# A change to a kernel

A Trainium2 kernel in raw Bass. Each change is traced through the code before it is run; then its result is given, and at the end why.

## The inputs

From the reference program:

~~~python
D_MODEL = 1024
BATCH = 1
SEQ = 2048
DEPTH = 2
DEC_BATCH = 8
DEC_SEQ = 4
PAST_LEN = 4096
PAGE_SIZE = 128
HEAD_DIM = 128
H_A = 4
H_B = 4
H_C = 4
H_D = 4
W_A = H_A * HEAD_DIM
W_B = H_B * HEAD_DIM
W_C = H_C * HEAD_DIM
W_D = H_D * HEAD_DIM
CONV_W = 4
CHUNK = 64
Q_BLOCK = 128
D_BRANCHES = ((128, 1), (512, 4), (2048, 16))
D_WIN_MAX = 2048
RET_DECAY_EXP0 = 5.0
ALIBI_MAX_BIAS = 8.0
FORGET_BIAS_INIT = 3.0
EPS = 1e-6
N_EVEN = (DEPTH + 1) // 2
N_ODD = DEPTH // 2
EVEN_SPLITS = (W_A, W_A, W_A, W_A, H_A, H_A, W_B, W_B, W_B, W_B)
ODD_SPLITS = (W_C, W_C, W_C, W_C, H_C, W_D, W_D, W_D, W_D)
EVEN_IN = 4 * W_A + 2 * H_A + 4 * W_B
ODD_IN = 4 * W_C + H_C + 4 * W_D
kernel_name = 'hybrid_deltanet_retention_fox_dilated_step'
F32 = jnp.float32
~~~

The reference program's inputs, by name, type and shape:

~~~text
x_prompt: float32 [1, 2048, 1024]
x_sample: float32 [8, 4, 1024]
cache_fox_k: float32 [320, 1, 128, 4, 128]
cache_fox_v: float32 [320, 1, 128, 4, 128]
cache_fox_logf: float32 [320, 1, 128, 4]
page_table: int32 [8, 32]
cache_win_k: float32 [1, 8, 2048, 4, 128]
cache_win_v: float32 [1, 8, 2048, 4, 128]
state_delta: float32 [1, 8, 4, 128, 128]
state_delta_conv: float32 [1, 8, 3, 1536]
state_ret: float32 [1, 8, 4, 128, 128]
norm_even: float32 [1, 1024]
w_in_even: float32 [1, 1024, 4104]
conv_w: float32 [1, 4, 1536]
a_log: float32 [1, 4]
dt_bias: float32 [1, 4]
a_norm: float32 [1, 128]
b_norm: float32 [1, 512]
w_out_even: float32 [1, 1024, 1024]
norm_odd: float32 [1, 1024]
w_in_odd: float32 [1, 1024, 4100]
c_q_norm: float32 [1, 128]
c_k_norm: float32 [1, 128]
f_bias: float32 [1, 4]
d_q_norm: float32 [1, 128]
d_k_norm: float32 [1, 128]
w_out_odd: float32 [1, 1024, 1024]
~~~

## The kernel

This version passes the check below. Parts that the changes do not touch are left out, as marked.

~~~python
from contextlib import ExitStack
import numpy as np
import concourse.bass as bass
from concourse import mybir
from concourse.alu_op_type import AluOpType as ALU
F32 = mybir.dt.float32
I32 = mybir.dt.int32
ACT = mybir.ActivationFunctionType
X = mybir.AxisListType.X
P = 128
D_MODEL = 1024
KT = D_MODEL // P
T = 2048
TILES = T // P
B = 8
L = 4
TS = B * L
NT = T + TS
CH = 416
NC = NT // CH
H = 4
HD = H * P
G = 4
PAGE = 128
NPG = 32
NPHYS = 320
WBUF = 2048
WT = 7
EPS = 1e-6
BIG = 1e30
SCALE = P ** -0.5
EVEN_OFF = {"A": (0, 512, 1024, 1536), "B": (2056, 2568, 3080, 3592)}
# ... lines 33 to 39 stand in the diff
    lower = i[:, None] > i[None, :]
    c = {
        "ident": np.eye(P), "ones": np.ones((P, P)),
        "not_lower": np.where(lower, 0, BIG), "not_causal": np.where(lower, BIG, 0),
        "diag16": i[:, None] // 16 == i[None, :] // 16,
    }
    for s in (16, 32, 64):
        c[f"under{2 * s}"] = (i[:, None] // (2 * s) == i[None, :] // (2 * s)) & (i[:, None] // s > i[None, :] // s)
# ... lines 48 to 57 left out
    c["s_cols"] = np.broadcast_to((s[None, :] // L == np.arange(B)[:, None]).reshape(1, -1), (P, B * TS))
    c["s_rows"] = pad(s[:, None] // L == np.arange(B)[None, :])
    r = np.arange(4 * H)
    c["head_cols"] = pad((r[:, None] // L == np.arange(HD)[None, :] // P))
# ... lines 62 to 67 left out
    def bias(d, h):
# ... lines 69 to 78 left out
    names, cols, at = {}, [], 0
# ... lines 80 to 89 left out
    for h in range(H):
# ... lines 91 to 95 left out
        ds = s[None, :] - s[:, None]
# ... lines 97 to 113 left out
def clear(nc, sems):
    with nc.Block() as block:
        @block.gpsimd
        def _(pool):
            for s in sems[0::5]:
                pool.sem_clear(s)
        @block.vector
        def _(dve):
            for s in sems[1::5]:
                dve.sem_clear(s)
        @block.scalar
        def _(act):
            for s in sems[2::5]:
                act.sem_clear(s)
        @block.sync
        def _(sp):
            for s in sems[3::5]:
                sp.sem_clear(s)
        @block.tensor
        def _(pe):
            for s in sems[4::5]:
                pe.sem_clear(s)
class Chip:
    pass
def load_tokens(nc, k, io):
    with ExitStack() as c:
        sem = lambda n: c.enter_context(nc.semaphore(n))
        const_loaded, vec_loaded = sem("const_loaded"), sem("vec_loaded")
# ... lines 142 to 147 stand in the diff
        vectors = [(k.g_even, io.norm_even[0].rearrange("(k p) -> p k", p=P)),
                   (k.g_odd, io.norm_odd[0].rearrange("(k p) -> p k", p=P)),
                   (k.b_norm, io.b_norm[0].rearrange("(k p) -> p k", p=P)),
                   (k.vec[:, 0:1], io.a_norm[0].unsqueeze(1)), (k.vec[:, 1:2], io.c_q_norm[0].unsqueeze(1)),
                   (k.vec[:, 2:3], io.c_k_norm[0].unsqueeze(1)), (k.vec[:, 3:4], io.d_q_norm[0].unsqueeze(1)),
                   (k.vec[:, 4:5], io.d_k_norm[0].unsqueeze(1)),
                   (k.small[32:36, 0:1], io.a_log[0].unsqueeze(1)), (k.small[32:36, 1:2], io.dt_bias[0].unsqueeze(1)),
# ... lines 155 to 157 left out
        def _(sp):
            sp.dma_start(k.pack, io.c_pack).then_inc(const_loaded, 16)
            sp.dma_start(conv_rows[0:24, :], io.state_delta_conv[0].rearrange("b r c -> (b r) c")).then_inc(rows_loaded, 16)
            sp.dma_start(conv_rows[24:28, :], io.conv_w[0]).then_inc(rows_loaded, 16)
            for t in range(TILES + 1):
                if t >= 2:
                    sp.wait_ge(x_turned, 2 * (t - 1))
                src = io.x_prompt[0, t * P:(t + 1) * P, :] if t < TILES else io.x_sample.rearrange("b l d -> (b l) d")
                n = P if t < TILES else TS
                sp.dma_start(xrow[0:n, t % 2, :], src).then_inc(x_loaded[t % 2], 16)
# ... lines 168 to 173 stand in the diff
            pe.wait_ge(rows_loaded, 32)
            for j in range(12):
                last = pe.transpose(k.ps[2][:, j * 28:(j + 1) * 28], conv_rows[:, j * P:(j + 1) * P], k.c("ident")[0:28, 0:28])
            last.then_inc(rows_turned, 1)
            for t in range(TILES + 1):
                n = P if t < TILES else TS
                pe.wait_ge(x_loaded[t % 2], 16 * (t // 2 + 1))
                for half, copied in ((0, left_copied), (1, right_copied)):
# ... lines 182 to 187 left out
                    last.then_inc(x_turned, 1)
        @block.vector
        def _(dve):
            dve.wait_ge(rows_turned, 1)
            dve.tensor_copy(k.conv_cols.rearrange("p a b -> p (a b)"), k.ps[2][:, 0:336]).then_inc(rows_copied, 1)
            for t in range(TILES + 1):
                n = P if t < TILES else TS
                dve.wait_ge(x_turned, 2 * t + 1)
                dve.tensor_copy(k.xT[:, 0:4, t * P:t * P + n],
                                k.ps[0].rearrange("p (j n) -> p j n", j=4)[:, :, 0:n]).then_inc(left_copied, 1)
        @block.scalar
        def _(act):
            for t in range(TILES + 1):
                n = P if t < TILES else TS
# ... lines 202 to 208 stand in the diff
        squared, summed, logged, rooted = sem("squared"), sem("summed"), sem("logged"), sem("rooted")
        sq = c.enter_context(nc.sbuf_tensor(f"sq_{layer}", [P, 2, NT], F32))
        block = c.enter_context(nc.Block())
        @block.scalar
        def _(act):
            for j in range(KT):
                if j >= 2:
                    act.wait_ge(summed, j - 1)
                act.activation(sq[:, j % 2, :], k.xT[:, j, :], ACT.Square).then_inc(squared, 1)
            act.wait_ge(summed, KT)
            for n in range(NC):
                act.activation(sq[:, 0, n * CH:(n + 1) * CH], k.ps[n][:, 0:CH], ACT.Ln, bias=k.eps,
                               scale=1.0 / D_MODEL).then_inc(logged, 1)
            act.wait_ge(logged, NC)
            act.activation(k.rstd[:, :], sq[:, 0, :], ACT.Exp, scale=-0.5).then_inc(rooted, 1)
        @block.tensor
        def _(pe):
            for j in range(KT):
                pe.wait_ge(squared, j + 1)
                for n in range(NC):
                    last = pe.matmul(k.ps[n][:, 0:CH], k.c("ones"), sq[:, j % 2, n * CH:(n + 1) * CH],
                                     start=(j == 0), stop=(j == KT - 1))
                last.then_inc(summed, 1)
    clear(nc, [squared, summed, logged, rooted])
def row_gates_even(nc, k, io):
    with ExitStack() as c:
        sem = lambda n: c.enter_context(nc.semaphore(n))
        w_loaded, w_zero, w_scaled = sem("gw_loaded"), sem("gw_zero"), sem("gw_scaled")
        row_ready, row_taken = sem("row_ready"), sem("row_taken")
        a_step, d_step = sem("gate_act"), sem("gate_dve")
        turned, cols_ready, stored = sem("gates_turned"), sem("gate_cols"), sem("g_stored")
# ... lines 240 to 244 left out
        block = c.enter_context(nc.Block())
        HI = slice(32, 36)
        @block.sync
        def _(sp):
            sp.wait_ge(w_zero, 1)
            wv = io.w_in_even[0].rearrange("(k p) c -> p k c", p=P)
            sp.dma_start(w[:, :, 0:4], wv[:, :, 2048:2052]).then_inc(w_loaded, 16)
            sp.dma_start(w[:, :, 32:36], wv[:, :, 2052:2056]).then_inc(w_loaded, 16)
            sp.dma_start(reset[HI, :], io.c_reset.broadcast_to([4, NT])).then_inc(w_loaded, 16)
            sp.wait_ge(d_step, 6)
            sp.dma_start(io.scr_g, rows[HI, :]).then_inc(stored, 16)
            sp.wait_ge(stored, 16)
        @block.vector
        def _(dve):
            dve.memset(w[:, :, :], 0.0).then_inc(w_zero, 1)
            dve.wait_ge(w_loaded, 48)
            dve.tensor_tensor(w[:, :, :], w[:, :, :], repeat(k.g_even, 2, 36), ALU.mult).then_inc(w_scaled, 1)
# ... lines 262 to 266 left out
            dve.tensor_scalar(rows[0:4, :], tmp[0:4, :], 0.5, 0.5, ALU.mult, ALU.add).then_inc(d_step, 1)
            dve.tensor_scalar(tmp2[HI, :], rows[HI, :], k.small[HI, 1:2], 0.0, ALU.add, ALU.max).then_inc(d_step, 1)
            dve.wait_ge(a_step, 4)
            dve.wait_ge(d_step, 2)
            dve.tensor_tensor(tmp2[HI, :], tmp2[HI, :], tmp[HI, :], ALU.add).then_inc(d_step, 1)
# ... lines 272 to 276 left out
            dve.tensor_tensor_scan(rows[HI, :], reset[HI, :], tmp2[HI, :], 0.0, ALU.mult, ALU.add).then_inc(d_step, 1)
# ... lines 278 to 285 left out
        def _(act):
            act.wait_ge(row_taken, NC)
            act.activation(tmp[0:4, :], rows[0:4, :], ACT.Tanh, scale=0.5).then_inc(a_step, 1)
            act.activation(tmp[HI, :], rows[HI, :], ACT.Abs, bias=k.small[HI, 1:2]).then_inc(a_step, 1)
            act.wait_ge(a_step, 2)
            act.activation(tmp[HI, :], tmp[HI, :], ACT.Exp, scale=-1.0).then_inc(a_step, 1)
            act.wait_ge(a_step, 3)
            act.activation(tmp[HI, :], tmp[HI, :], ACT.Ln, bias=k.one[HI, :]).then_inc(a_step, 1)
            act.activation(k.small[HI, 3:4], k.small[HI, 0:1], ACT.Exp).then_inc(a_step, 1)
        @block.tensor
        def _(pe):
            pe.wait_ge(w_scaled, 1)
            for n in range(NC):
                if n >= 2:
                    pe.wait_ge(row_taken, n - 1)
                for j in range(KT):
                    last = pe.matmul(k.ps[n % 2][0:36, 0:CH], w[:, j, :], k.xT[:, j, n * CH:(n + 1) * CH],
                                     start=(j == 0), stop=(j == KT - 1))
                last.then_inc(row_ready, 1)
            pe.wait_ge(d_step, 6)
            for half in range(2):
                pe.matmul(k.ps[2 + half][:, 0:324], k.c("ones"), k.zero[:, 0:324], start=True, stop=True)
                for t in range(9 * half, 17 if half else 9):
                    m = P if t < TILES else TS
                    a = 36 * (t - 9 * half)
# ... lines 311 to 344 stand in the diff
            pe.wait_ge(proj_taken, at - 1)
        for j in range(KT):
            last = pe.matmul(k.ps[at % 2][:, 0:CH], k.w[:, j, m * P:(m + 1) * P],
                             k.xT[:, j, n * CH:(n + 1) * CH], start=(j == 0), stop=(j == KT - 1))
        last.then_inc(proj_ready, 1)
    def vector(dve, at):
        m, n = ORDER[at // NC], at % NC
        dve.wait_ge(proj_ready, at + 1)
        for out, a, b in dst(m, n):
            r = k.rstd[:, n * CH + a:n * CH + b]
# ... lines 355 to 360 left out
    return [w_loaded, w_scaled, proj_ready, proj_taken], next_sync, next_pool, tensor, vector
ORDER = (3, 0, 1, 2)
PROJ = 4 * NC
SUMS = 2
def feature_sums(pe, k, src):
    for n in range(NC):
        last = pe.matmul(k.ps[SUMS + n][:, 0:CH], k.c("ones"), src[:, n * CH:(n + 1) * CH], start=True, stop=True)
    return last
class Order:
    def __init__(self, eng, sem):
        self.eng, self.sem, self.n = eng, sem, 0
    def after(self, ins):
        ins.then_inc(self.sem, 1)
        self.n += 1
        self.eng.wait_ge(self.sem, self.n)
def head_A(nc, k, io, h):
    with ExitStack() as c:
        sbuf = lambda n, s: c.enter_context(nc.sbuf_tensor(n, s, F32))[:]
        sem = lambda n: c.enter_context(nc.semaphore(n))
# ... lines 380 to 382 left out
        Kb, DT, A, N, NTr, N2, N2T, N4 = [grp[:, i, :] for i in range(8)]
# ... lines 384 to 392 left out
        sq = raw[:, 1, 0:NT]
        O = raw[:, 0, 0:NT]
# ... lines 395 to 407 left out
        s = {n: sem(n) for n in names}
        block = c.enter_context(nc.Block())
# ... lines 410 to 413 left out
        def _(sp):
            sp.dma_start(g_row, io.scr_g[bass.ds(h, 1), :].broadcast_to([P, NT])).then_inc(s["g_loaded"], 16)
            sp.wait_ge(s["conv_out"], 1)
            for m in range(3):
                col = bass.ds(h * P + m * HD, P)
                sp.dma_start(io.out_delta_conv_prompt[0, 0, :, col], convr[0:3, m * P:(m + 1) * P]).then_inc(s["out_stored"], 16)
# ... lines 420 to 422 left out
            sp.dma_start(S0, io.state_delta[0, :, bass.ds(h, 1), :, :].rearrange("b o k v -> k (b o) v")).then_inc(s["s_loaded"], 16)
            sp.wait_ge(s["s_kept"], TILES)
            sp.dma_start(io.out_delta_prompt[0, 0, bass.ds(h, 1)].rearrange("o k v -> (o k) v"), S[:, TILES % 2, :]).then_inc(s["out_stored"], 16)
            sp.wait_ge(s["sn_kept"], 1)
            sp.dma_start(io.out_delta_sample[0, :, bass.ds(h, 1), :, :].rearrange("b o k v -> k (b o) v"), S0).then_inc(s["out_stored"], 16)
# ... lines 428 to 430 left out
            sp.dma_start(io.scr_o[bass.ds(h, 1)].rearrange("o p n -> (o p) n"), O).then_inc(s["out_stored"], 16)
            sp.wait_ge(s["out_stored"], 16 * 9)
        @block.gpsimd
        def _(pool):
            p_pool(pool)
        @block.tensor
        def _(pe):
# ... lines 438 to 442 left out
            for at in range(PROJ):
# ... lines 444 to 446 left out
                if at == 13 or at == 18:
                    m = 0 if at == 13 else 1
                    pe.wait_ge(s["sq_done"], m + 1)
                    if m:
                        pe.wait_ge(s["ln_done"], NC)
# ... lines 452 to 475 left out
            for gi, (t0, ng, w) in enumerate(groups):
# ... lines 477 to 493 left out
                def turn(bank, src):
# ... lines 495 to 498 left out
                    last.then_inc(s["rows_turned"], 1)
# ... lines 500 to 738 left out
        def _(act):
            a = Order(act, s["act_order"])
            for b in (h, h + H):
                for dst, src in ((io.out_win_k_sample, io.cache_win_k), (io.out_win_v_sample, io.cache_win_v)):
                    act.dma_start(dst[0, bass.ds(b, 1), 0:WBUF - L].rearrange("b (g r) h d -> (b g) (r h d)", g=28),
                                  src[0, bass.ds(b, 1), L:WBUF].rearrange("b (g r) h d -> (b g) (r h d)", g=28)).then_inc(k.windows_shifted, 16)
            act.wait_ge(w_sems[3], NC)
            act.activation(Q[:, 3, :], Q[:, 3, :], ACT.Silu).then_inc(s["gate_done"], 1)
            for m in range(2):
# ... lines 748 to 750 left out
                act.activation(squares[m], Q[:, m, :], ACT.Square).then_inc(s["sq_done"], 1)
                act.wait_ge(s["ss_done"], m + 1)
                for n in range(NC):
                    act.activation(squares[m][:, n * CH:(n + 1) * CH], k.ps[SUMS + n][:, 0:CH], ACT.Ln, bias=k.eps).then_inc(s["ln_done"], 1)
                act.wait_ge(s["ln_done"], (m + 1) * NC)
                act.activation(squares[m], squares[m], ACT.Exp, scale=-0.5).then_inc(s["root_done"], 1)
                if m == 0:
# ... lines 758 to 760 left out
                    act.activation(hcol[:, 2, :], hcol[:, 1, :], ACT.Exp).then_inc(s["exp_out"], 1)
            act.wait_ge(s["conv_done"], 3)
            act.activation(Q[:, 2, :], Q[:, 2, :], ACT.Silu).then_inc(s["silu_done"], 1)
            for gi, (t0, ng, w) in enumerate(groups):
                act.wait_ge(s["exp_in"], 2 * gi + 1)
                act.activation(X1[0:w, 0:ng * w], X1[0:w, 0:ng * w], ACT.Exp, scale=-1.0).then_inc(s["exp_out"], 1)
                act.wait_ge(s["exp_in"], 2 * gi + 2)
                act.activation(DT[0:w, 0:ng * w], DT[0:w, 0:ng * w], ACT.Exp).then_inc(s["exp_out"], 1)
                act.activation(g_exp[:, 0:ng * w], g_row[:, t0:t0 + ng * w], ACT.Exp).then_inc(s["exp_out"], 1)
# ... lines 770 to 782 left out
            act.activation(sq, sq, ACT.Exp, scale=-0.5).then_inc(s["post_root"], 1)
    clear(nc, w_sems + list(s.values()))
def head_B(nc, k, io, h):
    with ExitStack() as c:
        sbuf = lambda n, s: c.enter_context(nc.sbuf_tensor(n, s, F32))[:]
        sem = lambda n: c.enter_context(nc.semaphore(n))
# ... lines 789 to 793 left out
        sq, O, mean = sbuf("sqB", [P, NT]), sbuf("OB", [P, NT]), k.qd
# ... lines 795 to 802 left out
        s = {n: sem(n) for n in names}
        block = c.enter_context(nc.Block())
        groups = [(g * G * P, G, P) for g in range(TILES // G)] + [(T, 1, TS)]
        @block.sync
        def _(sp):
            sp.dma_start(ret, io.c_ret[bass.ds(h, 1)].rearrange("o p n -> (o p) n")).then_inc(s["ret_loaded"], 16)
            sp.dma_start(R0, io.state_ret[0, :, bass.ds(h, 1), :, :].rearrange("b o k v -> k (b o) v")).then_inc(s["r0_loaded"], 16)
            sp.wait_ge(w_sems[2], 4 * NC)
            p_sync(sp)
            sp.wait_ge(s["r_kept"], TILES)
            sp.dma_start(io.out_ret_prompt[0, 0, bass.ds(h, 1)].rearrange("o k v -> (o k) v"), R[:, TILES % 2, :]).then_inc(s["stored_b"], 16)
            sp.wait_ge(s["rn_kept"], 1)
            sp.dma_start(io.out_ret_sample[0, :, bass.ds(h, 1), :, :].rearrange("b o k v -> k (b o) v"), R0).then_inc(s["stored_b"], 16)
            sp.wait_ge(s["post_b"], 1)
            sp.dma_start(io.scr_o[bass.ds(h + H, 1)].rearrange("o p n -> (o p) n"), O).then_inc(s["stored_b"], 16)
            sp.wait_ge(s["stored_b"], 16 * 3)
        @block.gpsimd
        def _(pool):
            p_pool(pool)
        @block.tensor
        def _(pe):
# ... lines 824 to 870 left out
            feature_sums(pe, k, sq).then_inc(s["var_out"], 1)
        @block.vector
        def _(dve):
# ... lines 874 to 878 left out
            dve.wait_ge(w_sems[3], 2 * NC)
# ... lines 880 to 886 left out
            for gi, (t0, ng, w) in enumerate(groups):
                Ktl, V, PT = [buf[:, gi % 2, i, :] for i in range(3)]
                dve.wait_ge(s["turned_b"], gi + 1)
                if w == P:
# ... lines 891 to 896 left out
                    for i in range(ng):
# ... lines 898 to 901 left out
                        dve.scalar_tensor_tensor(R[:, (tile + 1) % 2, :], R[:, tile % 2, :], ret[:, 257:258], k.ps[tile % 2][:, 0:P],
                                                 ALU.mult, ALU.add).then_inc(s["r_kept"], 1)
# ... lines 904 to 915 left out
            for n in range(NC):
                a, b = n * CH, (n + 1) * CH
                last = dve.scalar_tensor_tensor(O[:, a:b], k.ps[SUMS + n][:, 0:CH], -1.0 / P, O[:, a:b], ALU.mult, ALU.add)
            d.after(last)
            dve.tensor_tensor(sq, O, O, ALU.mult).then_inc(s["var_in"], 1)
            dve.wait_ge(s["root_b"], 1)
            d.after(dve.scalar_tensor_tensor(O, O, bn, sq, ALU.mult, ALU.mult))
# ... lines 923 to 925 left out
        def _(act):
            a = Order(act, s["act_b"])
            act.wait_ge(w_sems[3], NC)
            act.activation(Q[:, 3, :], Q[:, 3, :], ACT.Silu).then_inc(s["gate_b"], 1)
            tile = 0
            for gi, (t0, ng, w) in enumerate(groups):
                for i in range(ng):
                    act.wait_ge(s["o_made"], tile + 1)
                    act.copy(O[:, t0 + i * w:t0 + (i + 1) * w], k.ps[6 + tile % 2][:, 0:w]).then_inc(s["o_kept_b"], 1)
                    tile += 1
            act.wait_ge(s["var_out"], 1)
            for n in range(NC):
                last = act.activation(sq[:, n * CH:(n + 1) * CH], k.ps[SUMS + n][:, 0:CH], ACT.Ln, bias=k.eps, scale=1.0 / P)
            a.after(last)
            act.activation(sq, sq, ACT.Exp, scale=-0.5).then_inc(s["root_b"], 1)
    clear(nc, w_sems + list(s.values()))
def output_projection(nc, k, io, layer):
    with ExitStack() as c:
# ... lines 944 to 982 stand in the diff
        w_loaded, w_scaled = sem("fw_loaded"), sem("fw_scaled")
        row_ready, row_taken = sem("f_row_ready"), sem("f_row_taken")
        a_step, d_step = sem("f_act"), sem("f_dve")
        turned, cols_ready, stored = sem("f_turned"), sem("f_cols"), sem("f_stored")
        w = c.enter_context(nc.sbuf_tensor("fw", [P, KT, 4], F32))
        rows = c.enter_context(nc.sbuf_tensor("frows", [4, NT], F32))
        tmp = c.enter_context(nc.sbuf_tensor("ftmp", [4, NT], F32))
        one = c.enter_context(nc.sbuf_tensor("fones", [4, T], F32))
        block = c.enter_context(nc.Block())
        @block.sync
        def _(sp):
            sp.dma_start(w[:, :, :], io.w_in_odd[0].rearrange("(k p) c -> p k c", p=P)[:, :, 2048:2052]).then_inc(w_loaded, 16)
            sp.wait_ge(d_step, 4)
            sp.dma_start(io.scr_f, tmp[:, 0:T]).then_inc(stored, 16)
            sp.wait_ge(cols_ready, 1)
            sp.dma_start(io.out_fox_logf_prompt[0, 0].rearrange("(t p) h -> p t h", p=P), k.logf_cols[:, 0:TILES, :]).then_inc(stored, 16)
            sp.dma_start(io.out_fox_logf_sample.rearrange("b o l h -> (b o l) h"), k.logf_cols[0:TS, TILES, :]).then_inc(stored, 16)
            sp.wait_ge(stored, 48)
        @block.vector
        def _(dve):
            dve.memset(one[:, :], 1.0)
            dve.wait_ge(w_loaded, 16)
            dve.tensor_tensor(w[:, :, :], w[:, :, :], repeat(k.g_odd, 2, 4), ALU.mult).then_inc(w_scaled, 1)
            for n in range(NC):
# ... lines 1007 to 1010 left out
            dve.tensor_scalar(rows[:, :], rows[:, :], k.small[0:4, 2:3], 0.0, ALU.add, ALU.min).then_inc(d_step, 1)
# ... lines 1012 to 1014 left out
            dve.tensor_tensor_scan(tmp[:, 0:T], one[:, :], rows[:, 0:T], 0.0, ALU.mult, ALU.add).then_inc(d_step, 1)
# ... lines 1016 to 1020 left out
        def _(act):
            act.wait_ge(row_taken, NC)
            act.activation(tmp[:, :], rows[:, :], ACT.Abs, bias=k.small[0:4, 2:3]).then_inc(a_step, 1)
            act.wait_ge(a_step, 1)
            act.activation(tmp[:, :], tmp[:, :], ACT.Exp, scale=-1.0).then_inc(a_step, 1)
            act.wait_ge(a_step, 2)
            act.activation(tmp[:, :], tmp[:, :], ACT.Ln, bias=k.one[0:4, :]).then_inc(a_step, 1)
        @block.tensor
        def _(pe):
            pe.wait_ge(w_scaled, 1)
            for n in range(NC):
                if n >= 2:
                    pe.wait_ge(row_taken, n - 1)
                for j in range(KT):
                    last = pe.matmul(k.ps[n % 2][0:4, 0:CH], w[:, j, :], k.xT[:, j, n * CH:(n + 1) * CH],
                                     start=(j == 0), stop=(j == KT - 1))
                last.then_inc(row_ready, 1)
            pe.wait_ge(d_step, 2)
            pe.matmul(k.ps[2][:, 0:68], k.c("ones"), k.zero[:, 0:68], start=True, stop=True)
            for t in range(TILES + 1):
                m = P if t < TILES else TS
                last = pe.transpose(k.ps[2][0:m, 4 * t:4 * t + 4], rows[:, t * P:t * P + m], k.c("ident")[0:4, 0:4])
            last.then_inc(turned, 1)
    clear(nc, [w_loaded, w_scaled, row_ready, row_taken, a_step, d_step, turned, cols_ready, stored])
def head_attention(nc, k, io, h, branch):
    with ExitStack() as c:
        sbuf = lambda n, s: c.enter_context(nc.sbuf_tensor(f"{n}{branch}", s, F32))[:]
        sem = lambda n: c.enter_context(nc.semaphore(f"{n}_{branch}"))
        fox = branch == "C"
        ktok, vtok = sbuf("ktok", [P, TILES + 1, P]), sbuf("vtok", [P, TILES + 1, P])
        bias = sbuf("bias", [P, T])
# ... lines 1052 to 1056 left out
        sq = sc[:, 0:2, :].rearrange("p a n -> p (a n)")[:, 0:NT]
        O = k.qd
# ... lines 1059 to 1068 left out
        s = {n: sem(n) for n in names}
        block = c.enter_context(nc.Block())
# ... lines 1071 to 1080 left out
        def _(sp):
            src = io.scr_f[bass.ds(h, 1), :].broadcast_to([P, T]) if fox else io.c_window[bass.ds(h, 1)].rearrange("o p n -> (o p) n")
            sp.dma_start(bias, src).then_inc(s["bias_loaded"], 16)
            sp.wait_ge(w_sems[2], 4 * NC)
# ... lines 1085 to 1087 left out
            for dst, ap in ((kout, ktok), (vout, vtok)):
                sp.dma_start(dst[:, bass.ds(h, 1), :].rearrange("(t p) o d -> p t (o d)", p=P), ap[:, 0:TILES, :]).then_inc(s["stored"], 16)
            if fox:
                for dst, ap in ((ks, ktok), (vs, vtok)):
                    sp.dma_start(dst[:, bass.ds(h, 1), :].rearrange("t o d -> t (o d)"), ap[0:TS, TILES, :]).then_inc(s["stored"], 16)
            else:
                for dst, ap in ((io.out_win_k_sample, ktok), (io.out_win_v_sample, vtok)):
                    for b in range(B):
                        sp.dma_start(dst[0, b, WBUF - L:WBUF, bass.ds(h, 1), :].rearrange("l o d -> l (o d)"), ap[b * L:(b + 1) * L, TILES, :]).then_inc(s["stored"], 16)
            sp.wait_ge(s["o_done"], TILES)
            sp.dma_start(io.scr_o[bass.ds(h + (0 if fox else H), 1)].rearrange("o p n -> (o p) n")[:, 0:T], O[:, 0:T]).then_inc(s["stored"], 16)
            sp.wait_ge(s["stored"], 16 * (2 + (2 if fox else 2 * B) + 1))
        @block.gpsimd
        def _(pool):
            p_pool(pool)
        @block.tensor
        def _(pe):
            for at in range(PROJ):
                p_tensor(pe, at)
                if at == 11 or at == 16:
                    m = 0 if at == 11 else 1
                    pe.wait_ge(s["sq_done"], m + 1)
                    if m:
                        pe.wait_ge(s["ln_done"], NC)
# ... lines 1112 to 1263 left out
def sample_new_scores(nc, k, io):
    with ExitStack() as c:
        sem = lambda n: c.enter_context(nc.semaphore(n))
        prefix, dot, negated, centred = sem("new_prefix"), sem("new_dot"), sem("new_negated"), sem("new_centred")
        col = c.enter_context(nc.sbuf_tensor("newcol", [TS, H], F32))[:]
        block = c.enter_context(nc.Block())
        @block.tensor
        def _(pe):
            pe.matmul(k.ps[0][0:TS, 0:H], k.c("s_prefix")[0:TS, :], k.logf_cols[0:TS, TILES, :], start=True, stop=True).then_inc(prefix, 1)
            for f, keep in enumerate((k.foxs, k.wins)):
                for hh in range(H):
                    last = pe.matmul(k.ps[1 + f][0:TS, hh * TS:(hh + 1) * TS], keep[:, 1, hh, :], keep[:, 0, hh, :], start=True, stop=True)
                last.then_inc(dot, 1)
        @block.vector
        def _(dve):
            dve.memset(k.sc_all[:, :, :], -BIG)
            dve.memset(k.qpad[:, :, :, :], 0.0)
            dve.wait_ge(prefix, 1)
            dve.tensor_scalar(col, k.ps[0][0:TS, 0:H], -1.0, None, ALU.mult).then_inc(negated, 1)
            dve.wait_ge(dot, 2)
            dve.wait_ge(negated, 1)
            dve.tensor_tensor(k.snew[:, 0], k.ps[1][0:TS, 0:P].rearrange("p (h t) -> p h t", h=H), repeat(col, 2, TS), ALU.add).then_inc(centred, 1)
            dve.wait_ge(centred, 1)
            dve.tensor_tensor(k.snew[:, 0], k.snew[:, 0], repeat(k.c("s_bias")[0:TS, :], 1, H), ALU.add)
            dve.tensor_tensor(k.snew[:, 1], k.ps[2][0:TS, 0:P].rearrange("p (h t) -> p h t", h=H),
                              k.c("s_window")[0:TS, :].rearrange("p (h t) -> p h t", h=H), ALU.add)
    clear(nc, [prefix, dot, negated, centred])
def sample_attention(nc, k, io, b):
    with ExitStack() as c:
        sbuf = lambda n, s: c.enter_context(nc.sbuf_tensor(n, s, F32))[:]
        sem = lambda n: c.enter_context(nc.semaphore(n))
# ... lines 1295 to 1316 left out
        block = c.enter_context(nc.Block())
# ... lines 1318 to 1334 left out
        def _(sp):
            for p in range(ITEMS):
                if p >= RING:
                    sp.wait_ge(s["k_turned"], p - RING + 1)
                if p < NPG:
                    page = page_of(sp, p)
                    sp.dma_start(kring[:, p % RING, :], kf[bass.ds(page, 1)].rearrange("o t c -> (o t) c")).then_inc(k_loaded[p % RING], 16)
                    sp.dma_start(lfp[p:p + 1, :], lf[bass.ds(page, 1), :]).then_inc(s["lf_loaded"], 16)
                else:
                    sp.dma_start(kring[:, p % RING, :], window_tile(kw, p - NPG)).then_inc(k_loaded[p % RING], 16)
        @block.tensor
        def _(pe):
# ... lines 1347 to 1388 left out
            for p in range(ITEMS):
# ... lines 1390 to 1399 left out
                if p == NPG + 4:
                    pe.wait_ge(s["later_ready"], 1)
                    pe.matmul(k.ps[7][:, 0:P], k.c("later"), lft, start=True, stop=False)
                    pe.matmul(k.ps[7][:, 0:P], k.c("ones"), later, start=False, stop=True).then_inc(s["fbias_made"], 1)
# ... lines 1404 to 1432 left out
        def _(dve):
# ... lines 1434 to 1459 left out
            def sums(f):
                dve.wait_ge(s["exp_done"], f + 1)
                dve.tensor_reduce(sm[:, f, :], pr[:, parts[f], :].rearrange("p n g -> p g n"), X, ALU.add).then_inc(s["sums_ready"], 1)
# ... lines 1463 to 1485 left out
        def _(act):
# ... lines 1487 to 1492 left out
            def values(p):
                if p < NPG:
                    act.dma_start(vslot[p], vf[bass.ds(page_of(act, p), 1)].rearrange("o t c -> (o t) c")).then_inc(v_loaded[p // VG], 16)
# ... lines 1496 to 1507 left out
            for f in range(2):
                act.wait_ge(s["shifted"], f + 1)
                act.activation(pr[:, parts[f], :], pr[:, parts[f], :], ACT.Exp).then_inc(s["exp_done"], 1)
    clear(nc, k_loaded + v_loaded + list(s.values()))
def store_sample_heads(nc, k, io):
    with nc.semaphore("sample_stored") as stored:
        with nc.Block() as block:
            @block.sync
            def _(sp):
                sp.dma_start(io.scr_o[:, :, T:NT].rearrange("k p n -> p k n"), k.osample).then_inc(stored, 16)
                sp.wait_ge(stored, 16)
        clear(nc, [stored])
def write_tokens(nc, k, io):
    with ExitStack() as c:
        sem = lambda n: c.enter_context(nc.semaphore(n))
        turned, left, right, stored = sem("y_turned"), sem("y_left"), sem("y_right"), [sem("y_stored0"), sem("y_stored1")]
        row = c.enter_context(nc.sbuf_tensor("yrow", [P, 2, D_MODEL], F32))
        block = c.enter_context(nc.Block())
        @block.tensor
        def _(pe):
            for t in range(TILES + 1):
                n = P if t < TILES else TS
                for half, taken in ((0, left), (1, right)):
                    if t >= 2:
                        pe.wait_ge(taken, t - 1)
                    for j in range(4):
                        last = pe.transpose(k.ps[half + 2 * (t % 2)][0:n, j * P:(j + 1) * P], k.xT[:, 4 * half + j, t * P:t * P + n], k.c("ident"))
                    last.then_inc(turned, 1)
        @block.vector
        def _(dve):
            for t in range(TILES + 1):
                n = P if t < TILES else TS
                dve.wait_ge(turned, 2 * t + 1)
                if t >= 2:
                    dve.wait_ge(stored[t % 2], 16 * (t // 2))
                dve.tensor_copy(row[0:n, t % 2, 0:512], k.ps[2 * (t % 2)][0:n, :]).then_inc(left, 1)
        @block.scalar
        def _(act):
            for t in range(TILES + 1):
                n = P if t < TILES else TS
                act.wait_ge(turned, 2 * t + 2)
                if t >= 2:
                    act.wait_ge(stored[t % 2], 16 * (t // 2))
                act.copy(row[0:n, t % 2, 512:1024], k.ps[1 + 2 * (t % 2)][0:n, :]).then_inc(right, 1)
        @block.sync
        def _(sp):
            for t in range(TILES + 1):
                n = P if t < TILES else TS
                sp.wait_ge(left, t + 1)
                sp.wait_ge(right, t + 1)
                dst = io.out_y_prompt[0, t * P:t * P + n, :] if t < TILES else io.out_y_sample.rearrange("b l d -> (b l) d")
                sp.dma_start(dst, row[0:n, t % 2, :]).then_inc(stored[t % 2], 16)
            sp.wait_ge(stored[0], 16 * 9)
            sp.wait_ge(stored[1], 16 * 8)
def build(nc, io, const_names, stop=99):
    with ExitStack() as c:
# ... lines 1564 to 1566 left out
        k.xT, k.rstd = sb("xT", [P, KT, NT]), sb("rstd", [P, NT])
        k.pack = sb("pack", [P, width])
        k.c = lambda n: k.pack[:, const_names[n][0]:const_names[n][0] + const_names[n][1]]
        k.big = sb("big", [P, 4 * NT + KT * 4 * P + NT])
        k.qkvz = k.big[:, 0:4 * NT].rearrange("p (m n) -> p m n", m=4)
        k.w = k.big[:, 4 * NT:4 * NT + KT * 4 * P].rearrange("p (k n) -> p k n", k=KT)
        k.qd = k.big[:, 4 * NT + KT * 4 * P:]
        k.conv_cols, k.cw_head = sb("conv_cols", [P, 12, 28]), sb("cw_head", [P, 3, 4])
        k.gate_cols, k.logf_cols = sb("gate_cols", [P, 2, H, TILES + 1]), sb("logf_cols", [P, TILES + 1, H])
        k.g_even, k.g_odd, k.b_norm = sb("g_even", [P, KT]), sb("g_odd", [P, KT]), sb("b_norm", [P, H])
        k.vec, k.small, k.pages = sb("vec", [P, 5]), sb("small", [36, 4]), sb("pages", [1, B * NPG], I32)
        k.eps, k.one, k.zero = sb("eps", [P, 1]), sb("one", [P, 1]), sb("zero", [P, 324])
        k.ps4 = c.enter_context(nc.psum_tensor("ps0123", [P, 4 * 512], F32))[:]
        k.ps = [k.ps4[:, i * 512:(i + 1) * 512] for i in range(4)]
        k.ps += [c.enter_context(nc.psum_tensor(f"ps{i}", [P, 512], F32))[:] for i in range(4, 8)]
        with nc.semaphore("windows_shifted") as windows_shifted:
            k.windows_shifted = windows_shifted
            with nc.Block() as block:
                @block.vector
                def _(dve):
                    dve.memset(k.eps, EPS)
                    dve.memset(k.one, 1.0)
                    dve.memset(k.zero, 0.0)
                    dve.memset(k.small, 0.0)
            with nc.allow_non_contiguous_dma(reason="a few thousand single words, once"):
                load_tokens(nc, k, io)
# ... lines 1593 to 1618 stand in the diff
                k.qpad = sb("qpad", [P, 2, H, 4 * H])
                k.sc_all = sb("sc_all", [P, NPG + 1 + WT + 1, 4 * H])
                sample_new_scores(nc, k, io)
                with nc.Fori(0, B) as b:
                    sample_attention(nc, k, io, b)
                store_sample_heads(nc, k, io)
                output_projection(nc, k, io, 1)
            if stop > 3:
                write_tokens(nc, k, io)
            with nc.Block() as block:
                @block.sync
                def _(sp):
                    sp.wait_ge(windows_shifted, 16 * 2 * B)
# ... lines 1632 to 1634 left out
_OUTS = [("y_prompt", (1, T, D_MODEL)), ("y_sample", (B, L, D_MODEL)),
         ("fox_k_prompt", (1, 1, T, H, P)), ("fox_v_prompt", (1, 1, T, H, P)), ("fox_logf_prompt", (1, 1, T, H)),
         ("fox_k_sample", (B, 1, L, H, P)), ("fox_v_sample", (B, 1, L, H, P)), ("fox_logf_sample", (B, 1, L, H)),
         ("win_k_prompt", (1, 1, T, H, P)), ("win_v_prompt", (1, 1, T, H, P)),
         ("win_k_sample", (1, B, WBUF, H, P)), ("win_v_sample", (1, B, WBUF, H, P)),
         ("delta_prompt", (1, 1, H, P, P)), ("delta_conv_prompt", (1, 1, 3, 3 * HD)),
         ("delta_sample", (1, B, H, P, P)), ("delta_conv_sample", (1, B, 3, 3 * HD)),
         ("ret_prompt", (1, 1, H, P, P)), ("ret_sample", (1, B, H, P, P))]
# ... lines 1643 to 1686 left out
        self.scr_o = t["scr_o"]
# ... lines 1688 to 1696 left out
def declare(nc, inputs):
# ... lines 1698 to 1701 left out
    for n, a in given.items():
        arrays[f"in_{n}"] = a
        tensors[n] = nc.dram_tensor(f"in_{n}", a.shape, mybir.dt.from_np(a.dtype), kind="ExternalInput").ap()
    for n, shape in _OUTS:
        tensors[f"out_{n}"] = nc.dram_tensor(f"out_{n}", shape, F32, kind="ExternalOutput").ap()
    tensors["scr_g"] = nc.dram_tensor("scr_g", (H, NT), F32).ap()
    tensors["scr_f"] = nc.dram_tensor("scr_f", (H, T), F32).ap()
    tensors["scr_o"] = nc.dram_tensor("scr_o", (2 * H, P, NT), F32).ap()
# ... lines 1710 to 1714 left out
    io, arrays, names = declare(nc, inputs)
# ... lines 1716 to 1718 left out
~~~

## The check

Each version is built for the chip and then run in the instruction-level simulator with its race detector on. The run must end, and the outputs must be finite and agree with the reference within bounds. A version can fail by a data race, a semaphore race, a deadlock, NaN or inf, wrong values, a read of memory that it has not written, or a refusal by the build. The simulator fills memory that was never written with NaN and refuses most reads of bytes that still belong to an earlier tile.

## Change 1, to the kernel above

~~~diff
--- before.py
+++ after.py
@@ -33,7 +33,7 @@
 ODD_OFF = {"C": (0, 512, 1024, 1536), "D": (2052, 2564, 3076, 3588)}
 EVEN_IN = 4104
 ODD_IN = 4100
-WMAX = 2048
+NEXT = {"A": EVEN_OFF["B"][0] - EVEN_OFF["A"][0], "C": ODD_OFF["D"][0] - ODD_OFF["C"][0]}
 def shape_constants():
     i = np.arange(P)
     f = np.float32
@@ -142,6 +142,8 @@
         x_loaded = [sem("x_loaded0"), sem("x_loaded1")]
         rows_loaded, rows_turned, rows_copied = sem("rows_loaded"), sem("rows_turned"), sem("rows_copied")
         x_turned, left_copied, right_copied = sem("x_turned"), sem("left_copied"), sem("right_copied")
+        w_loaded, w_scaled = sem("w_loaded_first"), sem("w_scaled_first")
+        load_weights, scale_weights = head_weights(k, io, "A", 0, w_loaded, w_scaled)
         xrow = c.enter_context(nc.sbuf_tensor("xrow", [P, 2, D_MODEL], F32))
         conv_rows = c.enter_context(nc.sbuf_tensor("conv_rows", [28, 3 * HD], F32))
         block = c.enter_context(nc.Block())
@@ -168,6 +170,11 @@
             for dst, src in vectors:
                 sp.dma_start(dst, src).then_inc(vec_loaded, 16)
             sp.wait_ge(vec_loaded, 16 * len(vectors))
+            load_weights(sp)
+        @block.gpsimd
+        def _(pool):
+            pool.wait_ge(vec_loaded, 16 * len(vectors))
+            scale_weights(pool)
         @block.tensor
         def _(pe):
             pe.wait_ge(const_loaded, 16)
@@ -202,7 +209,7 @@
                 act.wait_ge(x_turned, 2 * t + 2)
                 act.copy(k.xT[:, 4:8, t * P:t * P + n],
                          k.ps[1].rearrange("p (j n) -> p j n", j=4)[:, :, 0:n]).then_inc(right_copied, 1)
-    clear(nc, [const_loaded, vec_loaded, *x_loaded, rows_loaded, rows_turned, rows_copied, x_turned, left_copied, right_copied])
+    clear(nc, [const_loaded, vec_loaded, *x_loaded, rows_loaded, rows_turned, rows_copied, x_turned, left_copied, right_copied, w_loaded, w_scaled])
 def token_norms(nc, k, layer):
     with ExitStack() as c:
         sem = lambda n: c.enter_context(nc.semaphore(f"{n}_{layer}"))
@@ -311,34 +318,27 @@
                     last = pe.transpose(k.ps[2 + half][0:m, a:a + 36], rows[:, t * P:t * P + m], k.c("ident")[0:36, 0:36])
                 last.then_inc(turned, 1)
     clear(nc, [w_loaded, w_zero, w_scaled, row_ready, row_taken, a_step, d_step, turned, cols_ready, stored])
-def head_weights(k, io, branch, h, w_loaded, w_scaled):
+def head_weights(k, io, branch, col, w_loaded, w_scaled):
     layer = 0 if branch in EVEN_OFF else 1
     wv = (io.w_in_even if layer == 0 else io.w_in_odd)[0].rearrange("(k p) c -> p k c", p=P)
     offs = (EVEN_OFF if layer == 0 else ODD_OFF)[branch]
     gain = k.g_even if layer == 0 else k.g_odd
     def sync(sp):
         for m in range(4):
-            sp.dma_start(k.w[:, :, m * P:(m + 1) * P], wv[:, :, bass.ds(h * P + offs[m], P)]).then_inc(w_loaded, 16)
+            sp.dma_start(k.w[:, :, m * P:(m + 1) * P], wv[:, :, bass.ds(col + offs[m], P)]).then_inc(w_loaded, 16)
     def gpsimd(pool):
         pool.wait_ge(w_loaded, 64)
         pool.tensor_tensor(k.w[:, :, :], k.w[:, :, :], repeat(gain, 2, 4 * P), ALU.mult).then_inc(w_scaled, 1)
         pool.wait_ge(w_scaled, 1)
     return sync, gpsimd
-def first_weights(nc, k, io, branch):
-    with nc.semaphore(f"w_loaded_{branch}0") as w_loaded, nc.semaphore(f"w_scaled_{branch}0") as w_scaled:
-        load, scale = head_weights(k, io, branch, 0, w_loaded, w_scaled)
-        with nc.Block() as block:
-            @block.sync
-            def _(sp):
-                load(sp)
-            @block.gpsimd
-            def _(pool):
-                scale(pool)
-        clear(nc, [w_loaded, w_scaled])
 def project_head(nc, k, io, c, branch, h, dst):
     sem = lambda n: c.enter_context(nc.semaphore(f"{n}_{branch}"))
     w_loaded, w_scaled, proj_ready, proj_taken = sem("w_loaded"), sem("w_scaled"), sem("proj_ready"), sem("proj_taken")
-    next_sync, next_pool = head_weights(k, io, branch, (h + 1) % H, w_loaded, w_scaled)
+    if branch in NEXT:
+        col = (h + 1) * P + (h + 1) // H * (NEXT[branch] - HD)
+    else:
+        col = (h + 1) % H * P
+    next_sync, next_pool = head_weights(k, io, branch, col, w_loaded, w_scaled)
     def tensor(pe, at):
         m, n = ORDER[at // NC], at % NC
         if at >= 2:
@@ -944,39 +944,92 @@
         sem = lambda n: c.enter_context(nc.semaphore(f"{n}_{layer}"))
         wout = c.enter_context(nc.sbuf_tensor(f"wout{layer}", [P, KT, D_MODEL], F32))[:]
         o = k.big[:, 0:2 * KT * CH].rearrange("p (s k n) -> p s k n", s=2, k=KT)
-        wo_loaded, o_loaded = sem("wo_loaded"), [sem("o_loaded0"), sem("o_loaded1")]
+        wo_loaded, o_loaded = [sem(f"wo_loaded{m}") for m in range(KT)], [sem("o_loaded0"), sem("o_loaded1")]
+        w_loaded, w_scaled = sem("w_loaded_next"), sem("w_scaled_next")
+        load_weights, scale_weights = head_weights(k, io, "C", 0, w_loaded, w_scaled)
         y_made, y_added = sem("y_made"), sem("y_added")
+        sq_made, sq_added, sq_summed, logged = sem("sq_made"), sem("sq_added"), sem("sq_summed"), sem("logged")
+        sq, total = [c.enter_context(nc.sbuf_tensor(f"{n}{layer}", [P, w, CH], F32))[:] for n, w in (("osq", 2), ("ototal", NC))]
         block = c.enter_context(nc.Block())
         w = io.w_out_even[0] if layer == 0 else io.w_out_odd[0]
         @block.sync
         def _(sp):
-            sp.dma_start(wout, w.rearrange("(k p) n -> p k n", p=P)).then_inc(wo_loaded, 16)
-            for n in range(NC):
-                if n >= 2:
-                    sp.wait_ge(y_made, (n - 1) * KT)
-                sp.dma_start(o[:, n % 2], io.scr_o[:, :, n * CH:(n + 1) * CH].rearrange("k p n -> p k n")).then_inc(o_loaded[n % 2], 16)
+            for m in range(KT):
+                sp.dma_start(wout[:, :, m * P:(m + 1) * P], w.rearrange("(k p) n -> p k n", p=P)[:, :, m * P:(m + 1) * P]).then_inc(wo_loaded[m], 16)
+            if layer == 0:
+                load_weights(sp)
+        @block.gpsimd
+        def _(pool):
+            if layer == 0:
+                scale_weights(pool)
         @block.tensor
         def _(pe):
-            pe.wait_ge(wo_loaded, 16)
+            def sum_squares(n):
+                pe.wait_ge(sq_added, (n + 1) * KT)
+                if n >= 2:
+                    pe.wait_ge(logged, n - 1)
+                pe.matmul(k.ps[4 + n % 2][:, 0:CH], k.c("ones"), total[:, n, :], start=True, stop=True).then_inc(sq_summed, 1)
             for n in range(NC):
                 pe.wait_ge(o_loaded[n % 2], 16 * (n // 2 + 1))
                 for m in range(KT):
                     at = n * KT + m
+                    if n == 0:
+                        pe.wait_ge(wo_loaded[m], 16)
                     if at >= 4:
                         pe.wait_ge(y_added, at - 3)
                     for j in range(KT):
                         last = pe.matmul(k.ps[at % 4][:, 0:CH], wout[:, j, m * P:(m + 1) * P], o[:, n % 2, j, :],
                                          start=(j == 0), stop=(j == KT - 1))
                     last.then_inc(y_made, 1)
+                    if layer == 0 and n and m == 2:
+                        sum_squares(n - 1)
+            if layer == 0:
+                sum_squares(NC - 1)
         @block.vector
         def _(dve):
+            def add_square(at):
+                n, m = divmod(at, KT)
+                dve.wait_ge(sq_made, at + 1)
+                if m == 0:
+                    dve.tensor_copy(total[:, n, :], sq[:, at % 2, :]).then_inc(sq_added, 1)
+                else:
+                    dve.wait_ge(sq_added, at)
+                    dve.tensor_tensor(total[:, n, :], total[:, n, :], sq[:, at % 2, :], ALU.add).then_inc(sq_added, 1)
             for n in range(NC):
                 for m in range(KT):
                     at = n * KT + m
                     dve.wait_ge(y_made, at + 1)
                     x = k.xT[:, m, n * CH:(n + 1) * CH]
                     dve.tensor_tensor(x, x, k.ps[at % 4][:, 0:CH], ALU.add).then_inc(y_added, 1)
-    clear(nc, [wo_loaded, *o_loaded, y_made, y_added])
+                    if layer == 0 and at:
+                        add_square(at - 1)
+            if layer == 0:
+                add_square(NC * KT - 1)
+        @block.scalar
+        def _(act):
+            def log_sums(n):
+                act.wait_ge(sq_summed, n + 1)
+                act.activation(total[:, n, :], k.ps[4 + n % 2][:, 0:CH], ACT.Ln, bias=k.eps, scale=1.0 / D_MODEL).then_inc(logged, 1)
+            for n in range(2):
+                act.dma_start(o[:, n], io.scr_o[:, :, n * CH:(n + 1) * CH].rearrange("k p n -> p k n")).then_inc(o_loaded[n], 16)
+            for n in range(NC):
+                for m in range(KT):
+                    at = n * KT + m
+                    if layer == 0:
+                        act.wait_ge(y_added, at + 1)
+                        if at >= 2:
+                            act.wait_ge(sq_added, at - 1)
+                        act.activation(sq[:, at % 2, :], k.xT[:, m, n * CH:(n + 1) * CH], ACT.Square).then_inc(sq_made, 1)
+                        if n and m == 4:
+                            log_sums(n - 1)
+                if n + 2 < NC:
+                    act.wait_ge(y_made, (n + 1) * KT)
+                    act.dma_start(o[:, n % 2], io.scr_o[:, :, (n + 2) * CH:(n + 3) * CH].rearrange("k p n -> p k n")).then_inc(o_loaded[n % 2], 16)
+            if layer == 0:
+                log_sums(NC - 1)
+                act.wait_ge(logged, NC)
+                act.activation(k.rstd, total.rearrange("p n c -> p (n c)"), ACT.Exp, scale=-0.5).then_inc(logged, 1)
+    clear(nc, [*wo_loaded, *o_loaded, y_made, y_added, w_loaded, w_scaled, sq_made, sq_added, sq_summed, logged])
 def row_gates_odd(nc, k, io):
     with ExitStack() as c:
         sem = lambda n: c.enter_context(nc.semaphore(n))
@@ -1593,26 +1646,21 @@
             token_norms(nc, k, 0)
             row_gates_even(nc, k, io)
             if stop > 1:
-                first_weights(nc, k, io, "A")
                 with nc.Fori(0, H) as h:
                     head_A(nc, k, io, h)
             if stop > 2:
-                first_weights(nc, k, io, "B")
                 with nc.Fori(0, H) as h:
                     head_B(nc, k, io, h)
             if stop > 3:
                 output_projection(nc, k, io, 0)
-                token_norms(nc, k, 1)
                 row_gates_odd(nc, k, io)
                 k.foxs, k.wins = sb("foxs", [P, 3, H, TS]), sb("wins", [P, 3, H, TS])
                 k.foxv, k.winv = sb("foxv", [TS, H, P]), sb("winv", [TS, H, P])
                 k.snew, k.osample = sb("snew", [TS, 2, H, TS]), sb("osample", [P, 2 * H, TS])
             if stop > 4:
-                first_weights(nc, k, io, "C")
                 with nc.Fori(0, H) as h:
                     head_attention(nc, k, io, h, "C")
             if stop > 5:
-                first_weights(nc, k, io, "D")
                 with nc.Fori(0, H) as h:
                     head_attention(nc, k, io, h, "D")
             if stop > 6:
~~~

### Trace

1. Hunks in order.
 - `WMAX` goes and `NEXT` comes in: column distances A to B and C to D.
 - `load_tokens`: two semaphores, a weight load of `k.w` on SP and a scale on Pool; clear list extended.
 - `head_weights`: takes `col` in place of `h`; `first_weights` is removed.
 - `project_head`: `col` from `NEXT` for A and C, the modulo form for B and D.
 - `output_projection`: `wout` in 8 slices, `o` loads moved from SP to ACT, C's weights loaded at layer 0, squares and sums fused in (`sq`, `total`, PSUM banks 4 and 5, semaphores `sq_made`, `sq_added`, `sq_summed`, `logged`, `w_loaded`, `w_scaled`).
 - `build`: four `first_weights` calls and `token_norms(nc, k, 1)` removed.

2. `NEXT`. A gives 2056 - 0 = 2056; C gives 2052 - 0 = 2052. For A with h = 0, `(h + 1) * P + (h + 1) // H * (NEXT[branch] - HD)` is 128 + 0 = 128; h = 2 gives 384; h = 3 gives 512 + 1544 = 2056. Adding `offs` 0, 512, 1024, 1536 yields 2056, 2568, 3080, 3592, exactly `EVEN_OFF["B"]`. For C, h = 3 gives 512 + 1540 = 2052, hence 2052, 2564, 3076, 3588, exactly D. The last column end is 3592 + 128 = 3720 under 4104, and 3716 under 4100. B and D keep `(h + 1) % H * P`, which parses as ((h+1)%H)*P. The gain is per layer, so A's pass scales B's weights by the right `g_even`, and C's scales D's by `g_odd`. The one new form is `//` on the loop value; `%` was already used on it, and how the builder lowers `//` is not printed. `WMAX` is not read in any printed line; a use in an omitted line cannot be excluded.

3. `load_tokens`. Are the gains present when Pool scales? SP runs `sp.wait_ge(vec_loaded, 16 * len(vectors))`, then four DMAs, `w_loaded` = 64. Pool waits for the same full `vec_loaded` count, which every vector DMA must meet, then for 64, then multiplies. `k.g_even` is in `vectors`. `k.big` is allocated in `build` before the call. The scale ends in `pool.wait_ge(w_scaled, 1)`, so both semaphores are final before `clear`, and both are in its list.

4. Does anything overwrite `k.w` between there and `head_A`? `token_norms` has its own `sq_{layer}`. `row_gates_even` allocates in lines 240 to 244, left out; its names are `w`, `rows`, `tmp`, `tmp2`, `reset`, sliced like the tensors of `row_gates_odd`, but the lines are unseen. Nothing printed there names `k.big` or `k.w`, so no conflict is shown.

5. Removed handoffs A to B and C to D. Previously the last pass loaded head 0 of its own branch by the same `p_sync`/`p_pool`, into the same buffer at the same time; only the columns differ. After `Fori` for A comes B's directly. B's first pass reads what `pool.wait_ge(w_scaled, 1)` finished in A's last block. For C, the producer is `load_weights(sp)` and `scale_weights(pool)` under `layer == 0`; nothing printed in `row_gates_odd` touches `k.w`. The handoffs hold.

6. Does `o` overlap `k.w` now that both load in one block? `o` spans columns 0 to 2 * 8 * 416 = 6656 of `k.big`; `k.w` begins at 4 * 2080 = 8320. Disjoint.

7. `wout` slices: m covers columns m*128 to m*128+127 with its own semaphore. PE waits `wo_loaded[m]` at n = 0 before the first use of slice m. Covered for all eight, and later n follow on the same engine.

8. `o` loads on ACT. n = 0 and 1 go out at the start. After chunk n ACT waits `y_made` >= (n+1)*8 and loads n+2 into slot n%2: after chunk 0, y_made >= 8, o[0] gets chunk 2; after chunk 2, y_made >= 24, o[0] gets chunk 4; after chunk 3, n + 2 = 5 stops. `y_made` rides on the last matmul of each block, and the Trainium skill (TensorE: Matmul & The Clock Gate) states that matmuls start and complete in program order, so slot n%2 has been read. PE waits `o_loaded[0]` at 16, 32, 48; only one DMA per semaphore is in flight, since the next follows PE's wait on the previous. This meets the warning in DMA: Bandwidth & Descriptors on shared semaphores.

9. Square ring. ACT at `at` waits `y_added` >= at+1 (xT block written) and, from at = 2, `sq_added` >= at-1. At 2 that is 1, so add 0 has read slot 0; at 20 it is 19, so add 18 is done; at 39 it is 38, add 37. DVE's add waits `sq_made` >= at+1 before reading. For m > 0 it also waits `sq_added` >= at, so its own earlier write to `total[:, n, :]` is complete, which the Trainium skill (VectorE: DVE Perf Modes) requires on one engine. m = 0 copies fresh, hence no NaN from unwritten `total`.

10. Sums. PE `sum_squares(n)` waits `sq_added` >= (n+1)*8: 8 for n = 0, 24 for n = 2, 40 for n = 4. Bank 4 + n%2 is separate from y's banks 0 to 3. Reuse for n = 2 waits `logged` >= 1, for n = 4 `logged` >= 3: the Ln of n-2 has drained the bank. ACT's Ln waits `sq_summed` >= n+1 before reading the bank and overwriting `total[:, n, :]`, which PE has then read. The final Exp waits `logged` >= 5 and reads all of `total`, 5*416 = 2080 columns, into `k.rstd`. All operands are fp32 on engines allowed to reach PSUM or SBUF.

11. Can the four engines cycle? Take n = 1. PE makes y 8, 9, 10, then at m = 2 waits `sq_added` >= 8. The eighth add is `add_square(7)`, issued by DVE after y 8, which PE has made; it needs square 7, which ACT gives after `y_added` >= 8 and `sq_added` >= 6. It is met. ACT reaches `log_sums(0)` after square 12, needing y 12, which PE makes after sum 0. PE's own `y_added` >= at-3 needs DVE, which at `add_square(at-1)` needs square at-1 only. For n = 4, sum 3 waits `logged` >= 2, Ln 1 having been issued in chunk 2. At the end, `add_square(39)` gives `sq_added` = 40, sum 4, Ln 4, Exp. Does ACT's blocking delay an `o` load fatally? Chunk 3's load follows chunk 1's squares and Ln 0, which need PE only up to y 15 and sum 0. No cycle.

12. Layer 1. None of the squares, sums or weight jobs is issued; ACT only loads `o`. The unused semaphores are cleared at 0. `k.rstd` replaces the removed `token_norms(1)` at layer 0: the sum over 8 blocks, then ones-matmul over partitions, `scale=1.0 / D_MODEL`, exponent -0.5, the same quantity as before.

13. Names and space. `logged_0` repeats a name `token_norms` used; `rows_turned` is likewise created both by `load_tokens` and, through `s[...]`, by `head_A`, with scopes ended, so a repeat builds. Space at layer 1, the fuller call: xT 66560, rstd 8320, big 57984, small tensors about 4650, late tensors about 12350, wout 32768, new 3328 + 8320, about 194300 bytes of roughly 212992. That leaves about 18.7 KB for `pack`, whose width stands in omitted lines; the printed constants come to some 2000 columns, about 8 KB. The total cannot be closed but no overflow is shown.

14. Forecast. No fault was found. The riskiest new access is ACT's in-place Ln over `total[:, n, :]`, closed by `act.wait_ge(sq_summed, n + 1)`; next is the prefetch across branches, closed by the arithmetic of `NEXT`. What remains are `//` on a loop value, omitted uses of `WMAX` and the width of `pack`. The change is expected to pass.

Verdict before the run: it passes the check (chance of passing: 85 in 100).

### Result

The version passed the check.

## Why change 1 passed

A near version deadlocked:

~~~text
DeadlockException: Deadlock detected!
simulate(): machine quiescent with 41 timeline(s) still parked — deadlock:
  core 0 I-3561: parked on SemWait { wait: SyncWait { sync_type: semaphore, id: 211, ant_name: Some("logged_0"), wait_mode: sem_ge_imm, wait_value: Some(1), wait_reg: None }, receive_overhead_ns: 29 }
  core 0 I-3817: parked on SemWait { wait: SyncWait { sync_type: semaphore, id: 206, ant_name: Some("y_made_0"), wait_mode: sem_ge_imm, wait_value: Some(28), wait_reg: None }, receive_overhead_ns: 7 }
[cut]
~~~

From that version to this one:

~~~diff
--- before.py
+++ after.py
@@ -1008,6 +1008,9 @@
         @block.scalar
         def _(act):
-            for n in range(NC):
-                act.dma_start(o[:, n % 2], io.scr_o[:, :, n * CH:(n + 1) * CH].rearrange("k p n -> p k n")).then_inc(o_loaded[n % 2], 16) if n < 2 else None
+            def log_sums(n):
+                act.wait_ge(sq_summed, n + 1)
+                act.activation(total[:, n, :], k.ps[4 + n % 2][:, 0:CH], ACT.Ln, bias=k.eps, scale=1.0 / D_MODEL).then_inc(logged, 1)
+            for n in range(2):
+                act.dma_start(o[:, n], io.scr_o[:, :, n * CH:(n + 1) * CH].rearrange("k p n -> p k n")).then_inc(o_loaded[n], 16)
             for n in range(NC):
                 for m in range(KT):
@@ -1018,11 +1021,11 @@
                             act.wait_ge(sq_added, at - 1)
                         act.activation(sq[:, at % 2, :], k.xT[:, m, n * CH:(n + 1) * CH], ACT.Square).then_inc(sq_made, 1)
+                        if n and m == 4:
+                            log_sums(n - 1)
                 if n + 2 < NC:
                     act.wait_ge(y_made, (n + 1) * KT)
                     act.dma_start(o[:, n % 2], io.scr_o[:, :, (n + 2) * CH:(n + 3) * CH].rearrange("k p n -> p k n")).then_inc(o_loaded[n % 2], 16)
             if layer == 0:
-                for n in range(NC):
-                    act.wait_ge(sq_summed, n + 1)
-                    act.activation(total[:, n, :], k.ps[4 + n % 2][:, 0:CH], ACT.Ln, bias=k.eps, scale=1.0 / D_MODEL).then_inc(logged, 1)
+                log_sums(NC - 1)
                 act.wait_ge(logged, NC)
                 act.activation(k.rstd, total.rearrange("p n c -> p (n c)"), ACT.Exp, scale=-0.5).then_inc(logged, 1)
~~~

The easiest place to break is the Ln of the per-chunk sums, because PE and ACT wait on each other there. In `sum_squares(n)` PE runs `pe.wait_ge(logged, n - 1)` before it reuses bank 4 + n%2. It calls this in mid-stream, after m == 2 of the next chunk. So `sum_squares(2)`, at n = 3, needs `logged` >= 1 before y block 27 can be made. The line that keeps it right is `if n and m == 4:` with `log_sums(n - 1)`, inside ACT's square loop: Ln 0 goes out in chunk 1, after square 12.

The near version issued every Ln after all 40 squares. PE stopped at `logged_0` >= 1 with y blocks 0 to 26 made, so `y_made` was 27. DVE waits `y_made` >= at+1 = 28 for block 27. The message shows both values, 1 and 28. ACT, needing `y_added` >= 28 for square 27, could not reach any Ln; its own wait is cut from the message, so that link comes from the code.

The rule is the code's own: each engine runs its stream in order, so an increment must stand ahead of any wait that depends on what its consumer makes after waiting for it.

On a chip. No chip run of this version is shown, and a pass in the simulator leaves that open.

The trace in hindsight. The forecast was right. Step 11 decided it: it places `log_sums(0)` after square 12 and finds it needs only y 12 and sum 0. Step 10 gives the bank waits, `logged` >= 1 for n = 2 and >= 3 for n = 4, both recounted as correct. Step 11 follows sums 0, 3 and 4 but does not walk sum 2, where the near version stopped; Ln 0's placement there covers it.

One word is false: step 14 calls the Ln over `total[:, n, :]` in-place, but it reads a PSUM bank and writes `total`, as step 10 has it. No conclusion rests on that word.

Steps 4 and 13 rested on left-out lines (the allocations of `row_gates_even`, the width of `pack`), and step 2 on unprinted lowering of `//` and possible uses of `WMAX`. The pass settles these for the build and simulator.

To carry over. When a reduction is fused into a loop and reuses two PSUM banks, check that the drain that frees a bank is issued on its engine before any work that depends on what the producer makes after waiting for that bank.
